# A change to a kernel

A Trainium2 kernel in Tile for eight cores. Each change is traced through the code before it is run; then its result is given, and at the end why.

## The inputs

From the reference program:

~~~python
D_MODEL = 1024
BATCH = 1
SEQ = 512
DEPTH = 1
GRID_W = 64
CTX_LEN = 256
MLA_HEADS = 8
QK_NOPE = 64
QK_ROPE = 32
QK_HEAD = QK_NOPE + QK_ROPE
V_HEAD = 64
Q_LORA = 256
KV_LORA = 128
AXIS_DIM = QK_ROPE // 2
ROPE_BASE = 10000.0
Q_BLOCK = 128
MLA_WIDTH = MLA_HEADS * V_HEAD
GMLP_GROUPS = 8
GMLP_GROUP_DIM = 64
GMLP_WIDTH = GMLP_GROUPS * GMLP_GROUP_DIM
CHUNK = 128
D_MIX = MLA_WIDTH + GMLP_WIDTH
KV_COLS = KV_LORA + QK_ROPE
Q_START = KV_COLS
U_START = KV_COLS + Q_LORA
V_START = U_START + GMLP_WIDTH
IN_COLS = V_START + GMLP_WIDTH
D_FF = 2816
N_MOD = 9
EPS = 1e-6
kernel_name = "hymba_mla_gmlp_macaron_dit_layer"
_drawn_inputs = setup_float32
def setup_float32(seed: int = 0) -> dict:
    key = jax.random.key(0)
    ks = jax.random.split(key, 26)
    f32 = jnp.float32
    def dense(k, shape, fan_in, gain=1.0):
        return jax.random.normal(k, shape, f32) * (gain * fan_in ** -0.5)
    def gain_vec(k, shape):
        return 1.0 + 0.02 * jax.random.normal(k, shape, f32)
    L = DEPTH
    return {
        "x": jax.random.normal(ks[0], (BATCH, SEQ, D_MODEL), f32),
        "c": jax.random.normal(ks[1], (BATCH, D_MODEL), f32),
        "ctx": jax.random.normal(ks[2], (BATCH, CTX_LEN, D_MODEL), f32),
        "c_ctx": jax.random.normal(ks[3], (D_MODEL,), f32),
        "w_ada": dense(ks[4], (L, D_MODEL, N_MOD * D_MODEL), D_MODEL, 0.5),
        "b_ada": 0.02 * jax.random.normal(ks[5], (L, N_MOD * D_MODEL), f32),
        "norm1_w": gain_vec(ks[6], (L, D_MODEL)),
        "ffn1_w1": dense(ks[7], (L, D_MODEL, D_FF), D_MODEL),
        "ffn1_w3": dense(ks[8], (L, D_MODEL, D_FF), D_MODEL),
        "ffn1_w2": dense(ks[9], (L, D_FF, D_MODEL), D_FF),
        "norm2_w": gain_vec(ks[10], (L, D_MODEL)),
        "w_in": dense(ks[11], (L, D_MODEL, IN_COLS), D_MODEL),
        "q_a_norm_w": gain_vec(ks[12], (L, Q_LORA)),
        "w_uq": dense(ks[13], (L, Q_LORA, MLA_HEADS * QK_HEAD), Q_LORA),
        "kv_a_norm_w": gain_vec(ks[14], (L, KV_LORA)),
        "w_ukv": dense(ks[15], (L, KV_LORA, MLA_HEADS * (QK_NOPE + V_HEAD)), KV_LORA),
        "q_norm_w": gain_vec(ks[16], (L, QK_HEAD)),
        "k_norm_w": gain_vec(ks[17], (L, QK_HEAD)),
        "v_norm_w": gain_vec(ks[18], (L, GMLP_GROUPS, GMLP_GROUP_DIM)),
        "w_s": dense(ks[19], (L, GMLP_GROUPS, CHUNK, CHUNK), CHUNK),
        "b_s": gain_vec(ks[20], (L, GMLP_GROUPS, CHUNK)),
        "w_out": dense(ks[21], (L, D_MIX, D_MODEL), D_MIX),
        "norm3_w": gain_vec(ks[22], (L, D_MODEL)),
        "ffn2_w1": dense(ks[23], (L, D_MODEL, D_FF), D_MODEL),
        "ffn2_w3": dense(ks[24], (L, D_MODEL, D_FF), D_MODEL),
        "ffn2_w2": dense(ks[25], (L, D_FF, D_MODEL), D_FF),
    }
def setup_float32(seed=0):
    import zlib
    import numpy as np
    out = dict(_drawn_inputs(seed))
    spreads = {}
    factors = {'ctx': 8.0,
     'c_ctx': 2.791,
     'b_ada': 2.837,
     'norm1_w': 8.0,
     'norm2_w': 8.0,
     'q_a_norm_w': 30.691,
     'w_uq': 2.962,
     'kv_a_norm_w': 35.809,
     'q_norm_w': 26.722,
     'k_norm_w': 30.375,
     'v_norm_w': 34.678,
     'b_s': 34.398,
     'norm3_w': 37.916}
    for name, (base, spread) in spreads.items():
        noise = np.random.default_rng([zlib.crc32(name.encode()), seed]).standard_normal(out[name].shape)
        drawn = base * np.exp(spread * noise) if base else spread * noise
        out[name] = __import__('jax').numpy.asarray(drawn.astype(out[name].dtype))
    for name, factor in factors.items():
        out[name] = (out[name] * factor).astype(out[name].dtype)
    return out
def setup_inputs():
    return {k: jnp.asarray(v).astype(jnp.bfloat16) for k, v in setup_float32(0).items()}
~~~

## The kernel

This version passes the check below.

~~~python
import numpy as np
import concourse.bass as bass
from concourse import mybir
BF = mybir.dt.bfloat16
F32 = mybir.dt.float32
FH = mybir.dt.float16
I32 = mybir.dt.int32
ALU = mybir.AluOpType
ACT = mybir.ActivationFunctionType
X = mybir.AxisListType.X
RG = [list(range(8))]
EPS = 1e-6
GSC = 1.0 / 64
RSS = 10.20185195878799
RSR, RSB, RSC = 2.5264356169986852, -1.675414360244762, 2.767891360046134
CORES = ("core_a", "core_b", "hbm")
def input_shard_spec():
    return {
        "ffn1_w1": (None, None, CORES),
        "ffn1_w3": (None, None, CORES),
        "ffn1_w2": (None, CORES, None),
        "ffn2_w1": (None, None, CORES),
        "ffn2_w3": (None, None, CORES),
        "ffn2_w2": (None, CORES, None),
        "w_uq": (None, None, CORES),
        "w_ukv": (None, None, CORES),
        "w_s": (None, CORES, None, None),
        "b_s": (None, CORES, None),
        "v_norm_w": (None, CORES, None),
    }
def rope_tables():
    rows = np.repeat(np.arange(8, dtype=np.float32), 64)
    cols = np.tile(np.arange(64, dtype=np.float32), 8)
    inv = (10000.0 ** (-np.arange(0, 16, 2, dtype=np.float32) / 16)).astype(np.float32)
    ar, ac = rows[:, None] * inv, cols[:, None] * inv
    ang = np.concatenate([ar, ar, ac, ac], axis=-1)
    sign = np.array(([-1.0] * 8 + [1.0] * 8) * 2, dtype=np.float32)
    cs = np.concatenate([np.cos(ang), np.sin(ang) * sign], axis=-1).astype(np.float32)
    return np.ascontiguousarray(cs.reshape(4, 128, 64).transpose(1, 0, 2))
PERM = [8 + i for i in range(8)] + list(range(8)) + [24 + i for i in range(8)] + [16 + i for i in range(8)]
SWAP = ((0, 8), (8, 0), (16, 24), (24, 16))
MT = [(0, 128), (128, 128), (256, 96)]
F = "fine"
def step(g):
    for v in g:
        if v is not F:
            return
def weave(main, *sides):
    for i, _ in enumerate(main):
        for start, g in sides:
            if i >= start:
                step(g)
def drain(*gens):
    live = list(gens)
    while live:
        live = [g for g in live if next(g, "end") != "end"]
def seq(*gens):
    for g in gens:
        yield from g
def pause(n):
    for _ in range(n):
        yield
def kernel(tc, ins, outs):
    nc = tc.nc
    with tc.manual_schedule(), \
            tc.sbuf_pool(name="sb", bufs=1) as sb, \
            tc.tile_pool(name="wk", bufs=2) as wk, \
            tc.tile_pool(name="dr", bufs=1, space=bass.MemoryType.DRAM) as dr, \
            tc.tile_pool(name="ps", bufs=2, space=bass.MemoryType.PSUM) as ps:
        body(tc, nc, ins, outs[0], sb, wk, dr, ps)
def body(tc, nc, ins, out, sb, wk, dr, ps):
    V, S, T, P, Q = nc.vector, nc.scalar, nc.tensor, nc.gpsimd, nc.sync
    def mk(name, shape, dt=BF):
        return sb.tile(shape, dt, name=name)
    def up_ps():
        return ps.tile([128, 2, 256], F32, tag="up", bufs=3, name="up")
    def dn_ps():
        return ps.tile([128, 512], F32, tag="dn", bufs=2, name="dn")
    def ms_ps(shape, dt=F32):
        return ps.tile(shape, dt, tag="ms", bufs=3, name="ms")
    mall1 = mk("mall1", [128, 8, 2, 2], F32)
    mall2 = mk("mall2", [128, 8, 7, 2], F32)
    rc1 = [[mk(f"rc1_{c}{t}", [128, 8, 128], FH) for t in range(2)] for c in range(3)]
    rc2 = [[mk(f"rc2_{c}{t}", [128, 8, 128]) for t in range(2)] for c in range(2)]
    rc3 = [mk(f"rc3_{c}", [128, 8, 128]) for c in range(4)]
    rc3 = [[t[:]] for t in rc3[:3]] + [[rc3[3][0:64], rc3[3][64:128]]]
    latA = [mk(f"latA{c}", [128, 2 if c == 0 else 4, 8, 32], FH) for c in range(3)]
    h2A = [mk(f"h2A{c}", [128, 8, 8, 32], FH) for c in range(2)]
    h3A = [[mk(f"h3A{c}{h}", [128, 8, 4, 32]) for h in range(2)] for c in range(2)]
    outS = [[mk(f"outS{c}{h}", [128, 512 if c == 3 else 1024]) for h in range(2 if c == 3 else 1)] for c in range(4)]
    rc3s = sum(rc3, [])
    shared = [mall1, mall2, *sum(rc1 + rc2 + h3A + outS, []), *latA, *h2A]
    ccm = tc.collective(replica_groups=RG, shared_outs=[t[:] for t in shared] + rc3s, sems=len(shared) + len(rc3s))
    cc = ccm.__enter__()
    slot = {id(t): s for t, s in zip(shared + rc3s, cc.sems)}
    def send(t, d, s, **kw):
        return cc.remote_dma_broadcast_einops(d, s, remote_sem=slot[id(t)], **kw)
    def arrive(t, n):
        cc.wait_inc(slot[id(t)], n, acquire=[t if any(t is a for a in rc3s) else t[:]])
    A2A = dict(rearrange="R (S p) (c e) -> S (c p) R e", sizes=dict(p=16, e=128))
    cvec = mk("cvec", [16, 128])
    nvec = mk("nvec", [24, 128])
    def ldvec(dst, i, n, q=Q):
        a = ins[n]
        a = a.rearrange("(o d) -> o d", o=1) if len(a.shape) == 1 else a
        q.dma_start(out=dst[i * 8:(i + 1) * 8, :], in_=a[0].rearrange("(t p) -> t p", p=128))
    xt = [mk(f"xt{c}", [128, 2, 1024]) for c in range(3)]
    xsrc = [ins["ctx"][0], ins["x"][0][0:256], ins["x"][0][256:512]]
    def ldx(c, ts=(0, 1)):
        for t in ts:
            Q.dma_start(out=xt[c][:, t, :], in_=xsrc[c].rearrange("(r t p) d -> t r p d", r=8, t=2)[t])
    ldx(0)
    ldvec(cvec, 0, "c", S)
    ldvec(cvec, 1, "c_ctx", S)
    tiny = mk("tiny", [1, 2], F32)
    V.memset(tiny[:], 0.0)
    def preload(func):
        S.activation(tiny[:, 1:2], tiny[:, 0:1], func)
    preload(ACT.Silu)
    spq = Q.partition_id()
    wada = ins["w_ada"][0].rearrange("(k p) f -> p k f", p=128)
    wa1 = mk("wa1", [128, 8, 256])
    wa2 = wk.tile([128, 8, 896], BF, tag="big", bufs=1, name="wa2")
    Q.dma_start(out=wa1[:], in_=wada[:, :, 0:2048].rearrange("p k (r f) -> r p k f", r=8)[bass.ds(spq, 1)].rearrange("r p k f -> (r p) k f"))
    bada1 = mk("bada1", [1, 256])
    bada2 = mk("bada2", [1, 896])
    Q.dma_start(out=bada1[:], in_=ins["b_ada"][:, 0:2048].rearrange("o (r f) -> r o f", r=8)[bass.ds(spq, 1)].rearrange("r o f -> (r o) f"))
    identf = mk("identf", [128, 128], F32)
    V.memset(identf[:], 1.0)
    P.affine_select(out=identf[:], in_=identf[:], compare_op=ALU.is_equal, fill=0.0, base=0, pattern=[[-1, 128]], channel_multiplier=1)
    for i, n in enumerate(["norm1_w", "norm2_w", "norm3_w"]):
        ldvec(nvec, i, n)
    w13 = [(mk("w1_1", [128, 8, 352])[:], mk("w3_1", [128, 8, 352])[:], mk("w2_1", [128, 3, 1024])[:])]
    def ldw(q, f, n):
        w = w13[f - 1][n]
        if n < 2:
            src = ins[f"ffn{f}_w{(1, 3)[n]}"][0].rearrange("(k p) f -> p k f", p=128)
            for k in (0, 4) if f == 2 else ():
                q.dma_start(out=w[:, k:k + 4], in_=src[:, k:k + 4])
            if f == 1:
                q.dma_start(out=w, in_=src)
        else:
            w2d = ins[f"ffn{f}_w2"][0]
            q.dma_start(out=w[:, 0:2, :], in_=w2d[0:256].rearrange("(k p) d -> p k d", p=128))
            q.dma_start(out=w[0:96, 2, :], in_=w2d[256:352])
    ldw(Q, 1, 0)
    scr = dr.tile([16, 1], F32, name="scr")
    gates = [0]
    def hold(ap):
        i = gates[0]
        gates[0] += 1
        Q.dma_start(out=scr[i:i + 1, :], in_=ap)
    ident = mk("ident", [128, 128])
    V.tensor_copy(ident[:], identf[:])
    identh = mk("identh", [128, 128], FH)
    V.tensor_copy(identh[:], identf[:])
    ones = mk("ones", [128, 64], FH)
    V.memset(ones[:], 1.0)
    warm = mk("warm", [128, 256], FH)
    V.memset(warm[:], 0.0)
    hilo = mk("hilo", [1, 2, 2])
    V.memset(hilo[:, :, 0:1], 1.0)
    V.memset(hilo[:, :, 1:2], 0.0)
    scf = mk("scf", [128, 2, 8], F32)
    sc = mk("sc", [128, 8, 2, 2])
    def rsqrt(xs, shape, tag):
        y, z, u, w = (wk.tile(shape, F32, tag=tag + c, name=tag + c) for c in "yzuw")
        V.tensor_scalar(y[:].bitcast(I32), xs.bitcast(I32), -0.5, float(0x5F3759DF - 2**31), ALU.mult, ALU.add)
        yield F
        if len(shape) == 2:
            for i in range(shape[1]):
                V.scalar_tensor_tensor(z[:, i:i + 1], y[:, i:i + 1], y[:, i:i + 1], xs[:, i:i + 1], ALU.mult, ALU.mult)
        else:
            V.tensor_tensor(z[:], y[:], y[:], ALU.mult)
            yield F
            V.tensor_tensor(z[:], z[:], xs, ALU.mult)
        yield F
        V.scalar_tensor_tensor(u[:], z[:], RSB, z[:], ALU.add, ALU.mult)
        V.scalar_tensor_tensor(w[:], z[:], -RSR, y[:], ALU.add, ALU.mult)
        yield F
        V.scalar_tensor_tensor(y[:], u[:], RSC, w[:], ALU.add, ALU.mult)
        yield F
        return y
    def fill(n, own=False, to=None):
        w = to[:, 0:256] if to is not None else dn_ps()[:, 0:256] if own else up_ps()[:, 0, :]
        for _ in range(n):
            T.matmul(w, identh[:], warm[:], start=True, stop=True)
    kT = mk("kT", [97, 768], FH)
    qT = mk("qT", [97, 512], FH)
    vaug = mk("vaug", [128, 6, 65])
    negm = mk("negm", [128, 4, 97])
    P.memset(kT[96:97, :], 1.0)
    P.memset(vaug[:], 1.0)
    P.memset(negm[:], 0.0)
    lats = [mk(f"lat{c}", [128, 2 if c == 0 else 4, 32], FH) for c in range(3)]
    for l in lats:
        P.memset(l[:], 0.0)
    pv = ms_ps([128, 40], BF)
    fill(2)
    T.transpose(pv[:, 0:16], cvec[:], ident[0:16, 0:16])
    S.activation(scf[:], pv[:, 0:16].rearrange("p (v t) -> p v t", v=2), ACT.Silu)
    scv = sc[:].rearrange("p t v h -> p v t h")
    V.tensor_copy(scv[:, :, :, 0], scf[:])
    V.tensor_tensor(scv[:, :, :, 1], scf[:], scv[:, :, :, 0], ALU.subtract)
    nw = mk("nw", [128, 3, 8], F32)
    mloc1 = mk("mloc1", [128, 2, 2], F32)
    mloc2 = mk("mloc2", [128, 7, 2], F32)
    def ada(n, w, b, dst, mall):
        pm = ms_ps([128, n, 2, 2])
        for i in range(n):
            for k in range(8):
                T.matmul(pm[:, i], w[:, k, i * 128:(i + 1) * 128], sc[:, k], start=(k == 0), stop=False)
            T.matmul(pm[:, i], b[:, i * 128:(i + 1) * 128], hilo[:], start=False, stop=True)
            if i % 2 == 1 and n > 2:
                yield
        V.tensor_reduce(dst[:], pm[:], X, ALU.add)
        arrive(mall, send(mall, mall[:].rearrange("p r m v -> p r (m v)"), dst[:].rearrange("p m v -> p (m v)"), repeat="R p f -> S p R f"))
        yield
    A1 = mk("A1", [128, 8, 2], F32)
    B1 = mk("B1", [128, 8, 2], F32)
    def mod(mall, i):
        return mall[:].rearrange("p r m v -> p (r m) v")[:, i * 8:(i + 1) * 8, :]
    held = []
    hT = [mk(f"hT{c}", [128, 8, 256], FH) for c in range(3)]
    xns = {}
    def pre_sq(ch):
        ss = wk.tile([128, 2], F32, tag="pss", name="pss")
        junk2 = wk.tile([128, 1024], BF, tag="part", bufs=4, name="junk2")
        d = 1 if ch == 0 else 0
        V.scalar_tensor_tensor(junk2[:], xt[ch][:, d, :], 1.0, xt[ch][:, d, :], ALU.mult, ALU.mult, accum_out=ss[:, d:d + 1])
        junk = wk.tile([128, 1024], BF, tag="pjunk", bufs=1, name="pjunk")
        S.activation(junk[:], xt[ch][:, 1 - d, :], ACT.Square, accum_out=ss[:, 1 - d:2 - d])
        return ss
    def pre_xn(ch, ss):
        m = wk.tile([128, 2], F32, tag="pm", name="pm")
        V.tensor_scalar(m[:], ss[:], RSS / 1024, RSS * EPS, ALU.mult, ALU.add)
        r = yield from rsqrt(m[:], [128, 2], "pn")
        yield
        xn = xt[ch][:].bitcast(FH)
        for t in range(2):
            V.tensor_scalar(xn[:, t, :], xt[ch][:, t, :], r[:, t:t + 1], None, ALU.mult)
        return xn
    def pre_tr(xn, q):
        pt = ms_ps([128, 4, 256], FH)
        for c in range(4):
            for t in range(2):
                T.transpose(pt[:, c, t * 128:(t + 1) * 128], xn[:, t, (q * 4 + c) * 128:(q * 4 + c + 1) * 128], identh[:])
        return pt
    def pre_mod(ch, pt, q, c):
        v, e = 1 if ch == 0 else 0, q * 4 + c
        if q:
            V.tensor_scalar(hT[ch][:, e, :], pt[:, c, :], A1[:, e, v:v + 1], B1[:, e, v:v + 1], ALU.mult, ALU.add)
        else:
            S.activation(hT[ch][:, e, :], pt[:, c, :], ACT.Identity, bias=B1[:, e, v:v + 1], scale=A1[:, e, v:v + 1])
    def pre(ch):
        ss = pre_sq(ch)
        if ch:
            yield from pause(2)
        xn = yield from pre_xn(ch, ss)
        if ch:
            yield from pause(2)
            for q in range(2):
                pt = pre_tr(xn, q)
                for c in range(4):
                    pre_mod(ch, pt, q, c)
                yield
        else:
            yield
            pts = [pre_tr(xn, q) for q in range(2)]
            yield
            for c in range(4):
                for q in range(2):
                    pre_mod(ch, pts[q], q, c)
    def part_mm(pd, lhs_list, w_list, n, js):
        last = len(lhs_list) - 1
        for j in js:
            T.matmul(pd, lhs_list[j], w_list[j][:, n * 512:(n + 1) * 512], start=(j == 0), stop=(j == last))
    def part_out(lhs_list, w_list, pt, n, act=True, up=False):
        pd = up_ps()[:].rearrange("p a b -> p (a b)") if up else dn_ps()[:]
        part_mm(pd, lhs_list, w_list, n, range(len(lhs_list)))
        if n == 0 or act:
            S.copy(pt[:, n * 512:(n + 1) * 512], pd)
        else:
            V.tensor_copy(pt[:, n * 512:(n + 1) * 512], pd)
    KORD = (0, 1, 4, 2, 5, 3, 6, 7)
    def ffn(f, rhs, dst, kouter=None, whole=False):
        w1, w3, w2 = w13[f - 1]
        dt = FH if f == 1 else BF
        gs = []
        pus = [up_ps() for _ in MT] if kouter else []
        if kouter:
            for i, k in enumerate(kouter):
                for pu, (m0, m) in zip(pus, MT):
                    T.matmul(pu[0:m, 0, :], w1[:, k, m0:m0 + m], rhs(k), start=(i == 0), stop=(i == 7))
                if i in (2, 5, 7):
                    yield
        for j, (m0, m) in enumerate(MT):
            pu = pus[j] if kouter else up_ps()
            for a, w in ((0, w1), (1, w3))[1 if kouter else 0:]:
                for k in range(8):
                    T.matmul(pu[0:m, a, :], w[:, k, m0:m0 + m], rhs(k), start=(k == 0), stop=(k == 7))
                if a == 0:
                    yield
            s = wk.tile([128, 256], F32, tag="silu", bufs=2, name="silu")
            S.activation(s[0:m, :], pu[0:m, 0, :], ACT.Silu)
            g = wk.tile([128, 256], dt, tag=f"g{j}", bufs=2, name=f"g{j}")
            V.scalar_tensor_tensor(g[0:m, :], pu[0:m, 1, :], GSC if f == 1 else 1.0, s[0:m, :], ALU.mult, ALU.mult)
            gs.append(g)
            held.append(s)
            yield
        for t in range(2):
            pt = wk.tile([128, 1024], dt, tag="part", bufs=4, name="part")
            inc, buf = 0, dst(t)
            lhs = [g[0:m, t * 128:(t + 1) * 128] for g, (_, m) in zip(gs, MT)]
            ws = [w2[0:m, j, :] for j, (_, m) in enumerate(MT)]
            if t == 0:
                pds = [dn_ps(), dn_ps()]
                for n in range(2):
                    part_mm(pds[n][:], lhs, ws, n, (0, 1))
                yield
            for n in range(2):
                if t == 0:
                    part_mm(pds[n][:], lhs, ws, n, (2,))
                    if f == 2 and n:
                        V.tensor_copy(pt[:, n * 512:(n + 1) * 512], pds[n][:])
                    else:
                        S.copy(pt[:, n * 512:(n + 1) * 512], pds[n][:])
                elif n and dst(0) is rc3[2]:
                    for h, pd in enumerate((dn_ps(), dn_ps())):
                        cs_ = slice(512 + 256 * h, 768 + 256 * h)
                        for j in range(3):
                            T.matmul(pd[:, 0:256], lhs[j], ws[j][:, cs_], start=(j == 0), stop=(j == 2))
                        (S.copy if h else V.tensor_copy)(pt[:, cs_], pd[:, 0:256])
                else:
                    part_out(lhs, ws, pt, n, up=n == 0)
                if f == 2:
                    bn = buf[n % len(buf)]
                    inc += send(bn, bn if len(buf) == 2 else bn[n * 64:(n + 1) * 64], pt[:, n * 512:(n + 1) * 512], **A2A)
                    if n == 1 or len(buf) == 2:
                        arrive(bn, inc)
                        inc = 0
                elif n == 1:
                    arrive(buf, send(buf, buf[:], pt[:], **A2A))
                if n or (t and not whole):
                    yield
    def ffn1(ch):
        return ffn(1, lambda k: hT[ch][:, k, :], lambda t: rc1[ch][t], KORD if ch == 0 else None, ch == 2)
    def ffn2(qc):
        return ffn(2, lambda k: h3A[qc][k // 4][:, :, k % 4, :].rearrange("e r (t p) -> e t r p", t=2), lambda t: rc3[2 * qc + t],
                   range(8) if qc == 0 else None)
    xg0 = pre(0)
    step(xg0)
    fill(11)
    drain(ada(2, wa1, bada1, mloc1, mall1))
    step(xg0)
    T.transpose(pv[:, 16:40], nvec[:], ident[0:24, 0:24])
    V.tensor_copy(nw[:], pv[:, 16:40].rearrange("p (m t) -> p m t", m=3))
    fill(5)
    hold(mloc1[0:1, 0, 0:1])
    ldw(Q, 1, 1)
    ldx(1)
    ldw(Q, 1, 2)
    Q.dma_start(out=wa2[:], in_=wada[:, :, 2048:9216].rearrange("p k (r f) -> r p k f", r=8)[bass.ds(spq, 1)].rearrange("r p k f -> (r p) k f"))
    Q.dma_start(out=bada2[:], in_=ins["b_ada"][:, 2048:9216].rearrange("o (r f) -> r o f", r=8)[bass.ds(spq, 1)].rearrange("r o f -> (r o) f"))
    ldx(2)
    wukv = mk("wukv", [128, 128])
    Q.dma_start(out=wukv[:], in_=ins["w_ukv"][0])
    wuq = mk("wuq", [128, 2, 96])
    Q.dma_start(out=wuq[:], in_=ins["w_uq"][0].rearrange("(k p) f -> p k f", p=128))
    nrm = mk("nrm", [128, 3])
    Q.dma_start(out=nrm[:, 0:1], in_=ins["kv_a_norm_w"].rearrange("o p -> p o"))
    Q.dma_start(out=nrm[:, 1:3], in_=ins["q_a_norm_w"].rearrange("o (k p) -> p (o k)", p=128))
    qkn = mk("qkn", [96, 2])
    Q.dma_start(out=qkn[:, 0:1], in_=ins["q_norm_w"].rearrange("o p -> p o"))
    Q.dma_start(out=qkn[:, 1:2], in_=ins["k_norm_w"].rearrange("o p -> p o"))
    qkw = mk("qkw", [128, 2, 32])
    Q.dma_start(out=qkw[:, 0, :], in_=ins["q_norm_w"][0:1, 64:96].to_broadcast([128, 32]))
    Q.dma_start(out=qkw[:, 1, :], in_=ins["k_norm_w"][0:1, 64:96].to_broadcast([128, 32]))
    ipn = np.zeros((32, 64), np.float32)
    ipn[np.arange(32), np.arange(32)] = 1
    ipn[np.array(PERM), 32 + np.arange(32)] = 1
    ipt = nc.inline_tensor(ipn, name="ipt")
    ipf = mk("ipf", [32, 64], F32)
    Q.dma_start(out=ipf[:], in_=ipt[:])
    cst = nc.inline_tensor(rope_tables(), name="ropetab")
    cs = mk("cs", [128, 4, 64], F32)
    Q.dma_start(out=cs[:], in_=cst[:])
    wv = mk("wv", [128, 64])
    Q.dma_start(out=wv[:], in_=ins["v_norm_w"][0].to_broadcast([128, 64]))
    bs = mk("bs", [128, 1])
    Q.dma_start(out=bs[:], in_=ins["b_s"][0].rearrange("o p -> p o"))
    wsn = mk("wsn", [128, 128])
    Q.dma_start(out=wsn[:], in_=ins["w_s"][0, 0])
    xres = mk("xres", [128, 6, 128])
    for j in range(6):
        v = (ins["ctx"][0] if j < 2 else ins["x"][0]).rearrange("(h r t p) (c e) -> h t r c p e", r=8, p=16, t=2, e=128)
        v = v[0 if j < 2 else j // 2 - 1, j % 2]
        Q.dma_start(out=xres[:, j, :], in_=v[bass.ds(spq, 1)].rearrange("r c p e -> (r c) p e"))
    bmt = nc.inline_tensor(np.kron(np.ones((8, 8), np.float32), np.eye(16, dtype=np.float32)), name="bmt")
    Bm = mk("Bm", [128, 128], F32)
    Q.dma_start(out=Bm[:], in_=bmt[:])
    step(xg0)
    V.scalar_tensor_tensor(A1[:], mod(mall1, 1), 1.0, nw[:, 0, :].unsqueeze(2).to_broadcast([128, 8, 2]), ALU.add, ALU.mult)
    V.tensor_copy(B1[:], mod(mall1, 0))
    drain(xg0)
    pr1, ada2 = pre(1), ada(7, wa2, bada2, mloc2, mall2)
    weave(ffn1(0), (2, pr1))
    drain(pr1)
    seln = np.zeros((2, 7, 8, 10, 8, 16), np.float16)
    for n, (v, i) in enumerate([(1, 0), (1, 2), (1, 1), (0, 0), (0, 2), (0, 1), (0, 5), (0, 4), (0, 3), (0, 6)]):
        for c in range(8):
            seln[v, i, c, n, c] = 1
    selt = nc.inline_tensor(seln.reshape(112, 10, 128), name="selt")
    sel = mk("sel", [112, 10, 128], FH)
    Q.dma_start(out=sel[:], in_=selt[:])
    win = ins["w_in"][0].rearrange("(k p) f -> p k f", p=128)
    wlat = mk("wlat", [128, 8, 416])
    wuv = mk("wuv", [128, 8, 2, 64])
    wo = mk("wo", [128, 1024])
    def mix_loads():
        hold(mloc2[0:1, 0, 0:1])
        Q.dma_start(out=wlat[:], in_=win[:, :, 0:416])
        win_uv = win[:, :, 416:1440].rearrange("p k (a r e) -> r p k a e", a=2, e=64)
        for a in range(2):
            Q.dma_start(out=wuv[:, :, a, :], in_=win_uv[bass.ds(spq, 1), :, :, a, :].rearrange("r p k e -> (r p) k e"))
        wod = ins["w_out"][0].rearrange("(a r e) d -> r a e d", a=2, e=64)
        for a in range(2):
            Q.dma_start(out=wo[a * 64:(a + 1) * 64, :], in_=wod[bass.ds(spq, 1), a].rearrange("r e d -> (r e) d"))
        yield
    def ffn2_loads():
        hold(MG[0:1, 0, 0:1])
        big = wk.tile([128, 8704], BF, tag="big", bufs=1, name="big2")
        w13.append((big[:, 0:2816].rearrange("p (k f) -> p k f", k=8), big[:, 2816:5632].rearrange("p (k f) -> p k f", k=8),
                    big[:, 5632:8704].rearrange("p (k f) -> p k f", k=3)))
        for n in range(3):
            ldw(Q, 2, n)
        yield
    MN = ["G1c", "A2c", "B2c", "G1x", "A2x", "B2x", "A3", "B3"]
    MG = mk("MG", [128, 8, 128], F32)
    CM = mk("CM", [128, 2, 7, 8], F32)
    CT = mk("CT", [112, 128], FH)
    def mods2():
        for v in range(2):
            P.tensor_copy(CM[:, v], mall2[:].rearrange("p r m v -> p (r m) v")[:, :, v].rearrange("p (i c) -> p i c", c=8))
        for i, n in ((2, 1), (5, 2)):
            P.tensor_scalar(CM[:, :, i, :], CM[:, :, i, :], 1.0, None, ALU.add)
            P.tensor_tensor(CM[:, :, i, :], CM[:, :, i, :], nw[:, n, :].unsqueeze(1).to_broadcast([128, 2, 8]), ALU.mult)
        P.tensor_scalar(CM[:, :, 0, :], CM[:, :, 0, :], 0.5 / GSC, None, ALU.mult)
        P.tensor_scalar(CM[:, 0, 6, :], CM[:, 0, 6, :], 0.5, None, ALU.mult)
        yield
        pc = ms_ps([112, 128])
        T.transpose(pc[:], CM[:].rearrange("p v i c -> p (v i c)"), identf[:])
        S.copy(CT[:], pc[:])
        yield
        yield from batch(0)
        yield from batch(1)
    def batch(b):
        pg = ms_ps([128, 4, 128])
        for i in range(4):
            T.matmul(pg[:, i, :], sel[:, 4 * b + i, :], CT[:], start=True, stop=True)
        S.copy(MG[:, 4 * b:4 * b + 4, :], pg[:])
        yield
    def gate_into(i, ws):
        for n in range(2):
            pg = up_ps()[:].rearrange("p a b -> p (a b)") if i == 0 else ms_ps([128, 512])[:]
            for c in range(4):
                T.matmul(pg[:, c * 128:(c + 1) * 128], sel[:, 8 + i, (4 * n + c) * 16:(4 * n + c) * 16 + 1].to_broadcast([112, 128]), CT[:], start=True, stop=True)
            S.copy(hT[0][:, 4 * i + 2 * n:4 * i + 2 * n + 2, :].rearrange("p a b -> p (a b)"), pg)
        for w in ws:
            P.tensor_tensor(w, w, hT[0][0:w.shape[0], 4 * i:4 * i + 4, :].rearrange("p a b -> p (a b)"), ALU.mult)
    def M(n):
        return MG[:, MN.index(n), :]
    def bc2(n):
        return M(n).unsqueeze(1).to_broadcast([128, 2, 128])
    x1 = [mk(f"x1_{c}", [128, 2, 128], F32) for c in range(3)]
    x2 = [mk(f"x2_{c}", [128, 2, 128], F32) for c in range(2)]
    h2 = [mk(f"h2_{c}", [128, 8, 32], FH) for c in range(3)]
    h3 = [mk(f"h3_{c}", [128, 8, 32]) for c in range(2)]
    def front(recv, idt, dst, gate, res, split=False):
        ss = wk.tile([128, 2], F32, tag="ss", name="ss")
        for t in range(2):
            pr = ms_ps([128, 128])
            for r in range(8):
                T.matmul(pr[:], idt[:], recv[t][:, r, :], start=(r == 0), stop=(r == 7))
            if gate:
                V.tensor_tensor(dst[:, t, :], pr[:], M(gate), ALU.mult)
                yield F
            V.tensor_tensor(dst[:, t, :], dst[:, t, :] if gate else pr[:], res[:, t, :], ALU.add)
            yield F
            junk = wk.tile([128, 128], BF, tag=f"junk{t}", name="junk")
            if t == 0:
                S.activation(junk[:], dst[:, t, :], ACT.Square, accum_out=ss[:, t:t + 1])
                if split:
                    yield
            else:
                V.scalar_tensor_tensor(junk[:], dst[:, t, :], 1.0, dst[:, t, :], ALU.mult, ALU.mult, accum_out=ss[:, t:t + 1])
        return ss
    def norm_T(x, ss, A, B, dst, dt, idt, fills=()):
        xa = wk.tile([128, 2, 128], F32, tag="xa", name="xa")
        V.tensor_tensor(xa[:], x, bc2(A), ALU.mult)
        yield from pause(2)
        if fills:
            fills[0]()
        pst = ms_ps([128, 2])
        T.matmul(pst[:], Bm[:], ss[:], start=True, stop=True)
        if fills:
            fills[1]()
        m = wk.tile([128, 2], F32, tag="m", name="m")
        V.tensor_scalar(m[:], pst[:], RSS / 1024, RSS * EPS, ALU.mult, ALU.add)
        yield F
        r = yield from rsqrt(m[:], [128, 2], "rn")
        hn = wk.tile([128, 2, 128], dt, tag="hn", name="hn")
        for t in range(2):
            V.scalar_tensor_tensor(hn[:, t, :], xa[:, t, :], r[:, t:t + 1], M(B), ALU.mult, ALU.add)
        yield from pause(2)
        for t in range(2):
            pt = ms_ps([128, 8, 16], dt)
            T.transpose(pt[:].rearrange("e c p -> e (c p)"), hn[:, t, :], idt[:])
            if t and fills:
                fills[2]()
            S.copy(dst[:, :, t * 16:(t + 1) * 16], pt[:])
        yield
    def owner1(ch):
        v = "c" if ch == 0 else "x"
        ss = yield from front(rc1[ch], identh, x1[ch], "G1" + v, xres[:, 2 * ch:2 * ch + 2, :], ch == 2)
        yield from norm_T(x1[ch][:], ss, "A2" + v, "B2" + v, h2[ch][:], FH, identh, fills=(lambda: fill(9), lambda: None, lambda: None) if ch == 2 else ())
        ms = [(0, 128)] + ([] if ch == 0 else [(160, 128), (288, 128)]) + [(128, 32)]
        pl = ms_ps([128, 4, 32])
        for i, (o, m) in enumerate(ms):
            for k in range(8):
                T.matmul(pl[0:m, i, :], wlat[:, k, o:o + m], h2[ch][:, k, :], start=(k == 0), stop=(k == 7))
        n = len(ms)
        V.tensor_copy(lats[ch][:, 0:n - 1, :], pl[:, 0:n - 1, :])
        V.tensor_copy(lats[ch][0:32, n - 1, :], pl[0:32, n - 1, :])
        arrive(latA[ch], send(latA[ch], latA[ch][:], lats[ch][:], repeat="R e m p -> S e m R p"))
        if ch == 1:
            yield
        if ch:
            arrive(h2A[ch - 1], send(h2A[ch - 1], h2A[ch - 1][:], h2[ch][:], repeat="R e c p -> S e c R p"))
        yield
    ip = mk("ip", [32, 64], FH)
    nrmf = mk("nrmf", [128, 3], F32)
    wukvn = mk("wukvn", [128, 128], FH)
    wuqn = mk("wuqn", [128, 2, 128], FH)
    qk96 = mk("qk96", [96, 2], F32)
    TQ = mk("TQ", [128, 4, 64], F32)
    TK = mk("TK", [128, 4, 64], F32)
    wvf = mk("wvf", [128, 64], F32)
    bsf = mk("bsf", [128, 1], F32)
    wsT = mk("wsT", [128, 128])
    mixT = mk("mixT", [128, 512])
    sgp = mk("sgp", [128, 4, 128])
    def small():
        P.tensor_copy(ip[:], ipf[:])
        P.tensor_copy(nrmf[:], nrm[:])
        P.tensor_scalar(wukvn[:], wukv[:], nrmf[:, 0:1], None, ALU.mult)
        P.memset(qk96[:], 1.0)
        P.tensor_copy(qk96[0:64, :], qkn[0:64, :])
        P.tensor_scalar(qk96[:, 0:1], qk96[:, 0:1], float(96 ** -0.5), None, ALU.mult)
        for k in range(2):
            P.tensor_scalar(wuqn[:, k, 0:96], wuq[:, k, :], nrmf[:, k + 1:k + 2], None, ALU.mult)
        for (d, s) in SWAP:
            P.tensor_copy(wuqn[:, :, 96 + d:104 + d], wuqn[:, :, 64 + s:72 + s])
    def tables():
        for i, tb in ((1, TK), (0, TQ)):
            wp = mk(f"wp{i}", [128, 64], F32)
            P.tensor_copy(wp[:, 0:32], qkw[:, i, :])
            for (d, s) in SWAP:
                P.tensor_copy(wp[:, 32 + d:40 + d], qkw[:, i, s:s + 8])
            P.tensor_tensor(tb[:], cs[:], wp[:].unsqueeze(1).to_broadcast([128, 4, 64]), ALU.mult)
            yield
        P.tensor_copy(wvf[:], wv[:])
        P.tensor_copy(bsf[:], bs[:])
        pw = ms_ps([128, 128], BF)
        T.transpose(pw[:], wsn[:], ident[:])
        S.copy(wsT[:], pw[:])
        yield
    small()
    ow0 = seq(ada2, mix_loads(), pause(2), mods2(), owner1(0))
    pr2 = pre(2)
    sml = tables()
    weave(ffn1(1), (0, ow0), (2, pr2))
    drain(pr2)
    def head(ch):
        q = ch > 0
        nm = 4 if q else 2
        la = latA[ch][:].rearrange("e m r p -> e m (r p)")
        sq = wk.tile([128, 3, 256], BF, tag="sqL", name="sqL")
        if q:
            P.tensor_tensor(sq[:, 0, :], la[:, 0, :], la[:, 0, :], ALU.mult)
            S.activation(sq[:, 1:3, :], la[:, 1:3, :], ACT.Square)
        else:
            S.activation(sq[:, 0, :], la[:, 0, :], ACT.Square)
        pk = dn_ps()
        kv = pk[:, 0:256].rearrange("p (t f) -> p t f", t=2)
        pe = pk[:, 256:384].rearrange("p (t f) -> p t f", t=2)
        if q:
            pq = up_ps()
        st = (pq[:, 1, 0:4] if q else pk[:, 384:388]).rearrange("p (j t) -> p j t", t=2)
        if q:
            qq = pq[:, 0, :].rearrange("p (t f) -> p t f", t=2)
        for t in range(2):
            sl = slice(t * 128, t * 128 + 128)
            T.matmul(kv[:, t, :], la[:, 0, sl], wukvn[:], start=True, stop=True)
            T.matmul(pe[:, t, :], la[0:32, nm - 1, sl], ip[:], start=True, stop=True)
            if q:
                for k in range(2):
                    T.matmul(qq[:, t, :], la[:, 1 + k, sl], wuqn[:, k, :], start=(k == 0), stop=(k == 1))
        if ch == 0:
            yield
        for t in range(2):
            sl = slice(t * 128, t * 128 + 128)
            T.matmul(st[:, 0, t:t + 1], sq[:, 0, sl], ones[:, 0:1], start=True, stop=True)
            if q:
                for k in range(2):
                    T.matmul(st[:, 1, t:t + 1], sq[:, 1 + k, sl], ones[:, 0:1], start=(k == 0), stop=(k == 1))
        kt = wk.tile([128, 2, 96], FH, tag="kt", name="kt")
        t1 = wk.tile([128, 2, 64], F32, tag="t1", name="t1")
        if q:
            qt = wk.tile([128, 2, 96], FH, tag="qt", name="qt")
            t2 = wk.tile([128, 2, 64], F32, tag="t2", name="t2")
        def rope():
            if q:
                V.tensor_tensor(t1[:], pe, TK[:, 2 * (ch - 1):2 * ch, :], ALU.mult)
                yield F
                V.tensor_tensor(t2[:], qq[:, :, 64:128], TQ[:, 2 * (ch - 1):2 * ch, :], ALU.mult)
                yield F
                V.tensor_tensor(t1[:, :, 0:32], t1[:, :, 0:32], t1[:, :, 32:64], ALU.add)
                yield F
                V.tensor_tensor(t2[:, :, 0:32], t2[:, :, 0:32], t2[:, :, 32:64], ALU.add)
                yield F
            else:
                V.tensor_tensor(t1[:, :, 0:32], pe[:, :, 0:32], qkw[:, 1, :].unsqueeze(1).to_broadcast([128, 2, 32]), ALU.mult)
        n = 4 if q else 3
        sm = wk.tile([128, 3, 2], F32, tag="sm", name="sm")
        XX = wk.tile([128, 4, 2], F32, tag="XX", name="XX")
        e = wk.tile([128, 6, 2], F32, tag="XE", name="XE")
        s2 = wk.tile([128, 2, 96], F32, tag="s2", name="s2")
        junk2 = wk.tile([128, 96], F32, tag="hjunk2", name="hjunk2")
        S.activation(s2[:, :, 0:64], kv[:, :, 0:64], ACT.Square)
        S.activation(s2[:, :, 64:96], pe[:, :, 0:32], ACT.Square)
        if q:
            for t in range(2):
                S.activation(junk2[:], qq[:, t, 0:96], ACT.Square, accum_out=sm[:, 2, t:t + 1])
        if q:
            yield
        for _ in rope():
            yield F
        V.tensor_reduce(sm[:, 0, :], s2[:, :, 0:64], X, ALU.add)
        V.tensor_reduce(sm[:, 1, :], s2[:, :, 64:96], X, ALU.add)
        yield F
        V.tensor_scalar(e[:, 0, :], st[:, 0, :], RSS / 128 / 96, RSS * EPS / 96, ALU.mult, ALU.add)
        yield F
        V.tensor_scalar(e[:, 5, :], sm[:, 1, :], RSS / 96, RSS * EPS, ALU.mult, ALU.add)
        yield F
        V.tensor_scalar(XX[:, 2, :], st[:, 0, :], RSS / 128, RSS * EPS, ALU.mult, ALU.add)
        yield F
        V.reciprocal(e[:, 1, :], e[:, 0, :])
        yield F
        if q:
            V.tensor_scalar(e[:, 3, :], st[:, 1, :], RSS * EPS / 256, RSS * EPS * EPS, ALU.mult, ALU.add)
            yield F
        V.scalar_tensor_tensor(e[:, 2, :], sm[:, 1, :], 96 * EPS, e[:, 0, :], ALU.add, ALU.mult)
        yield F
        V.tensor_tensor(e[:, 4, :], sm[:, 0, :], e[:, 1, :], ALU.mult)
        yield F
        V.scalar_tensor_tensor(XX[:, 0, :], sm[:, 0, :], RSS / 96, e[:, 2, :], ALU.mult, ALU.add)
        yield F
        V.scalar_tensor_tensor(XX[:, 1, :], e[:, 4, :], (RSS / 96) ** 2, e[:, 5, :], ALU.mult, ALU.add)
        yield F
        if q:
            V.scalar_tensor_tensor(XX[:, 3, :], sm[:, 2, :], RSS / 96, e[:, 3, :], ALU.mult, ALU.add)
            yield F
        yield
        Y = yield from rsqrt(XX[:, 0:n, :], [128, n, 2], f"rh{n}")
        def sc2(i, w):
            return Y[:, i, :].unsqueeze(2).to_broadcast([128, 2, w])
        V.tensor_tensor(kt[:, :, 0:64], kv[:, :, 0:64], sc2(0, 64), ALU.mult)
        yield F
        V.tensor_tensor(kt[:, :, 64:96], t1[:, :, 0:32], sc2(1, 32), ALU.mult)
        yield F
        if q:
            V.tensor_tensor(qt[:, :, 0:64], qq[:, :, 0:64], sc2(3, 64), ALU.mult)
            yield F
            V.tensor_tensor(qt[:, :, 64:96], t2[:, :, 0:32], sc2(3, 32), ALU.mult)
        yield from pause(2)
        pT = ms_ps([96, 2, 128], FH)
        for t in range(2):
            T.transpose(pT[:, t, :], kt[:, t, :], identh[:])
        S.activation(kT[0:96, ch * 256:(ch + 1) * 256], pT[:].rearrange("p t f -> p (t f)"), ACT.Copy, scale=qk96[:, 1:2])
        if q:
            pT2 = ms_ps([96, 2, 128], FH)
            for t in range(2):
                T.transpose(pT2[:, t, :], qt[:, t, :], identh[:])
            V.tensor_scalar(qT[0:96, (ch - 1) * 256:ch * 256], pT2[:].rearrange("p t f -> p (t f)"), qk96[:, 0:1], None, ALU.mult)
        V.tensor_tensor(vaug[:, 2 * ch:2 * ch + 2, 0:64], kv[:, :, 64:128], sc2(2, 64), ALU.mult)
        yield
    def gmlp(qc):
        ha = h2A[qc][:].rearrange("e c r p -> e c (r p)")
        uv = ms_ps([128, 2, 128])
        for t in range(2):
            for k in range(8):
                T.matmul(uv[:, t, :], ha[:, k, t * 128:t * 128 + 128], wuv[:, k, :, :].rearrange("p a e -> p (a e)"), start=(k == 0), stop=(k == 7))
        yield
        ge = wk.tile([128, 2, 128], F32, tag="ge", name="ge")
        S.activation(ge[:], uv[:], ACT.Gelu_apprx_tanh)
        s2 = wk.tile([128, 2, 64], F32, tag="gs2", name="gs2")
        S.activation(s2[:], ge[:, :, 64:128], ACT.Square)
        yield
        sm = wk.tile([128, 2], F32, tag="gsm", name="gsm")
        V.tensor_reduce(sm[:], s2[:], X, ALU.add)
        yield F
        V.tensor_scalar(sm[:], sm[:], RSS / 64, RSS * EPS, ALU.mult, ALU.add)
        yield F
        r = yield from rsqrt(sm[:], [128, 2], "rg")
        yield
        vn = wk.tile([128, 2, 64], BF, tag="vn", name="vn")
        for t in range(2):
            V.scalar_tensor_tensor(vn[:, t, :], ge[:, t, 64:128], r[:, t:t + 1], wvf[:], ALU.mult, ALU.mult)
            yield F
        sp = ms_ps([128, 2, 64])
        for t in range(2):
            T.matmul(sp[:, t, :], wsT[:], vn[:, t, :], start=True, stop=True)
        yield
        for t in range(2):
            V.scalar_tensor_tensor(sgp[:, 2 * qc + t, 64:128], sp[:, t, :], bsf[:], ge[:, t, 0:64], ALU.add, ALU.mult)
            yield F
    ow1, h0g = owner1(1), head(0)
    weave(ffn1(2), (0, ffn2_loads()), (0, sml), (0, ow0), (4, ow1))
    drain(ow0)
    h1g, g0g, g1g, o2g = head(1), gmlp(0), gmlp(1), owner1(2)
    step(h0g)
    step(o2g)
    step(ow1)
    drain(ow1)
    step(o2g)
    step(o2g)
    next(h0g)
    next(h0g)
    next(h0g)
    next(o2g)
    step(h1g)
    for _ in range(5):
        next(h0g)
        next(o2g)
        next(h0g)
    fill(6)
    step(o2g)
    step(o2g)
    preload(ACT.Gelu_apprx_tanh)
    for _ in range(4):
        next(h1g)
        next(h0g)
    next(h1g)
    step(o2g)
    drain(o2g)
    step(g0g)
    step(g0g)
    for _ in range(6):
        next(h1g)
        next(h0g, None)
    drain(h0g)
    fill(5, to=ms_ps([128, 256]))
    h2g = head(2)
    step(h1g)
    step(h1g)
    step(h1g)
    step(h2g)
    step(h1g)
    gate_into(0, [wo[:]])
    w2g = w13[1][2]
    gate_into(1, [w2g[:, 0, :], w2g[:, 1, :], w2g[0:96, 2, :]])
    step(g1g)
    step(g1g)
    preload(ACT.Exp)
    filler = ms_ps([128, 256])
    mxs = wk.tile([128, 4, 2], F32, tag="mxs", bufs=1, name="mxs")
    def scores_old(qc, t):
        i = 2 * qc + t
        p1 = ms_ps([128, 512]) if t else dn_ps()
        T.matmul(p1[:], qT[0:96, i * 128:(i + 1) * 128], kT[0:96, 0:512], start=True, stop=True)
        yield
        V.tensor_reduce(mxs[:, i, 0:1], p1[:], X, ALU.max)
    def scores_new(qc):
        p2 = up_ps()
        for t in range(2):
            i = 2 * qc + t
            T.matmul(p2[:, t, :], qT[0:96, i * 128:(i + 1) * 128], kT[0:96, 512:768], start=True, stop=True)
        yield
        V.tensor_reduce(mxs[:, 2 * qc:2 * qc + 2, 1], p2[:], X, ALU.max)
    def neg_max(qc):
        V.tensor_reduce(negm[:, 2 * qc:2 * qc + 2, 96:97], mxs[:, 2 * qc:2 * qc + 2, :], X, ALU.max, negate=True)
    def put_max(qc):
        pm = ms_ps([97, 2, 128])
        for t in range(2):
            T.matmul(pm[:, t, :], negm[:, 2 * qc + t, :], ident[:], start=True, stop=True)
        dst, src = qT[96:97, qc * 256:(qc + 1) * 256], pm[96:97].rearrange("p t f -> p (t f)")
        if qc == 0:
            S.copy(dst, src)
        else:
            V.tensor_copy(dst, src)
    pTs = [wk.tile([128, 6, 256], BF, tag="pT", name="pT") for _ in range(2)]
    def expo(qc, j):
        qs = slice(qc * 256, (qc + 1) * 256)
        pp = up_ps()
        for a in range(2):
            k = 2 * j + a
            T.matmul(pp[:, a, :], kT[:, k * 128:(k + 1) * 128], qT[:, qs], start=True, stop=True)
        S.activation(pTs[qc][:, 2 * j:2 * j + 2, :], pp[:], ACT.Exp)
    def values(qc):
        po = ms_ps([128, 2, 65])
        for t in range(2):
            for k in range(6):
                T.matmul(po[:, t, :], pTs[qc][:, k, t * 128:(t + 1) * 128], vaug[:, k, :], start=(k == 0), stop=(k == 5))
        yield
        rs = wk.tile([128, 2], F32, tag="rs", name="rs")
        V.reciprocal(rs[:], po[:, :, 64])
        yield F
        for t in range(2):
            V.tensor_scalar(sgp[:, 2 * qc + t, 0:64], po[:, t, 0:64], rs[:, t:t + 1], None, ALU.mult)
    def finish(qc):
        qs = slice(qc * 256, (qc + 1) * 256)
        pm = ms_ps([128, 2, 128], BF)
        for t in range(2):
            T.transpose(pm[:, t, :], sgp[:, 2 * qc + t, :], ident[:])
        yield
        V.tensor_copy(mixT[:, qs].rearrange("m (t r p) -> m r t p", t=2, r=8), pm[:].rearrange("m a (r t p) -> m (a r) t p", r=4, t=2))
        if qc == 0:
            fill(2)
    def project(qc):
        for t in range(2):
            pt = wk.tile([128, 1024], BF, tag="part", bufs=4, name="part")
            for n in range(2):
                part_out([mixT[:, (2 * qc + t) * 128:(2 * qc + t + 1) * 128]], [wo[:]], pt, n, act=qc == 1, up=n and qc == 0)
                yield F
            arrive(rc2[qc][t], send(rc2[qc][t], rc2[qc][t][:], pt[:], **A2A))
            yield
    def owner2(qc):
        ss = yield from front(rc2[qc], ident, x2[qc], None, x1[qc + 1], qc == 0)
        yield from norm_T(x2[qc][:], ss, "A3", "B3", h3[qc][:], BF, ident, fills=(lambda: None, lambda: (step(prj1), fill(9)), lambda: fill(3)) if qc == 0 else ())
        for h, buf in enumerate(h3A[qc]):
            arrive(buf, send(buf, buf[:].rearrange("e r c p -> e r (c p)"), h3[qc][:, 4 * h:4 * h + 4, :].rearrange("e c p -> e (c p)"), repeat="R p f -> S p R f"))
        yield
    so0, so1 = scores_old(0, 0), scores_old(0, 1)
    step(so0)
    step(so1)
    step(h2g)
    fill(10, to=filler)
    for _ in range(5):
        next(h2g)
        next(g0g)
    step(h2g)
    drain(so0)
    drain(so1)
    step(h2g)
    step(h2g)
    vals0 = values(0)
    sc0, sc1, sc2, sc3 = scores_new(0), scores_new(1), scores_old(1, 0), scores_old(1, 1)
    step(sc0)
    step(sc1)
    step(sc2)
    fill(4)
    drain(sc0)
    neg_max(0)
    put_max(0)
    step(sc3)
    drain(sc1)
    drain(sc2)
    drain(sc3)
    neg_max(1)
    expo(0, 0)
    fill(2, True)
    expo(0, 1)
    fill(3, True)
    put_max(1)
    expo(0, 2)
    fill(3, True)
    step(g0g)
    next(g0g)
    next(g0g)
    expo(1, 0)
    step(g0g)
    next(g1g)
    next(g1g)
    next(g0g)
    next(g0g)
    step(vals0)
    next(g1g)
    next(vals0)
    next(g1g)
    drain(vals0)
    expo(1, 1)
    fill(4)
    next(g1g)
    finish0 = finish(0)
    step(finish0)
    expo(1, 2)
    step(g1g)
    next(g1g)
    next(g1g)
    drain(finish0)
    step(g1g)
    drain(g1g)
    drain(project(0))
    preload(ACT.Silu)
    o20, o21 = owner2(0), owner2(1)
    drain(values(1))
    fill(4)
    drain(finish(1))
    prj1 = project(1)
    step(o20)
    step(prj1)
    step(o20)
    next(prj1)
    def owner3(i, h=0):
        qc, t = i // 2, i % 2
        n = len(rc3[i])
        ps_ = slice(h * 64, h * 64 + 128 // n)
        pr = ms_ps([128, 128])
        for r in range(8):
            T.matmul(pr[:], ident[ps_, :], rc3[i][h][:, r, :], start=(r == 0), stop=(r == 7))
        ob = wk.tile([128, 128], BF, tag="ob", name="ob")
        V.tensor_tensor(ob[ps_, :], pr[ps_, :], x2[qc][ps_, t, :], ALU.add)
        buf = outS[i][h]
        arrive(buf, send(buf, buf[:].rearrange("q (c e) -> q c e", e=128), ob[ps_, :], repeat="R (c p) e -> S (R p) c e", sizes=dict(p=16, e=128)))
        ov = out[0].rearrange("(h r t p) d -> h t r p d", r=8, t=2, p=16)[qc, t]
        Q.dma_start(out=ov[:, :, h * 512:h * 512 + 1024 // n], in_=buf[:])
        yield
    drain(o20)
    step(o21)
    fill(2)
    weave(ffn2(0), (0, o21))
    drain(o21)
    weave(ffn2(1), (1, owner3(0)), (3, owner3(1)))
    drain(owner3(2))
    drain(owner3(3))
    drain(owner3(3, 1))
    ccm.__exit__(None, None, None)
~~~

## The check

Each version is built for the chip and then run in the instruction-level simulator with its race detector on. The run must end, and the outputs must be finite and agree with the reference within bounds. A version can fail by a data race, a semaphore race, a deadlock, NaN or inf, wrong values, a read of memory that it has not written, or a refusal by the build. The simulator fills memory that was never written with NaN and refuses most reads of bytes that still belong to an earlier tile. Tile gives a tile its slot at its first write; tiles of one tag take their slots in the order in which the code first writes them, while other ready work may be reordered; a deadlock over slots is found when the kernel is built.

## Change 1, to the kernel above

~~~diff
--- before.py
+++ after.py
@@ -447,7 +447,7 @@
             P.tensor_tensor(CM[:, :, i, :], CM[:, :, i, :], nw[:, n, :].unsqueeze(1).to_broadcast([128, 2, 8]), ALU.mult)
         P.tensor_scalar(CM[:, :, 0, :], CM[:, :, 0, :], 0.5 / GSC, None, ALU.mult)
         P.tensor_scalar(CM[:, 0, 6, :], CM[:, 0, 6, :], 0.5, None, ALU.mult)
-        yield
+        yield from pause(2)
         pc = ms_ps([112, 128])
         T.transpose(pc[:], CM[:].rearrange("p v i c -> p (v i c)"), identf[:])
         S.copy(CT[:], pc[:])
@@ -692,8 +692,15 @@
             pT2 = ms_ps([96, 2, 128], FH)
             for t in range(2):
                 T.transpose(pT2[:, t, :], qt[:, t, :], identh[:])
-            V.tensor_scalar(qT[0:96, (ch - 1) * 256:ch * 256], pT2[:].rearrange("p t f -> p (t f)"), qk96[:, 0:1], None, ALU.mult)
-        V.tensor_tensor(vaug[:, 2 * ch:2 * ch + 2, 0:64], kv[:, :, 64:128], sc2(2, 64), ALU.mult)
+            if ch == 1:
+                V.tensor_scalar(qT[0:96, 0:256], pT2[:].rearrange("p t f -> p (t f)"), qk96[:, 0:1], None, ALU.mult)
+            else:
+                S.activation(qT[0:96, 256:512], pT2[:].rearrange("p t f -> p (t f)"), ACT.Copy, scale=qk96[:, 0:1])
+        if ch == 2:
+            for t in range(2):
+                S.activation(vaug[:, 4 + t, 0:64], kv[:, t, 64:128], ACT.Copy, scale=Y[:, 2, t:t + 1])
+        else:
+            V.tensor_tensor(vaug[:, 2 * ch:2 * ch + 2, 0:64], kv[:, :, 64:128], sc2(2, 64), ALU.mult)
         yield
     def gmlp(qc):
         ha = h2A[qc][:].rearrange("e c r p -> e c (r p)")
@@ -726,7 +733,7 @@
             V.scalar_tensor_tensor(sgp[:, 2 * qc + t, 64:128], sp[:, t, :], bsf[:], ge[:, t, 0:64], ALU.add, ALU.mult)
             yield F
     ow1, h0g = owner1(1), head(0)
-    weave(ffn1(2), (0, ffn2_loads()), (0, sml), (0, ow0), (4, ow1))
+    weave(ffn1(2), (0, sml), (0, ow0), (2, ffn2_loads()), (4, ow1))
     drain(ow0)
     h1g, g0g, g1g, o2g = head(1), gmlp(0), gmlp(1), owner1(2)
     step(h0g)
~~~

### Trace

1. The diff, in order.
 - `mods2`: the yield after the P work on `CM` becomes `pause(2)`. `pc` (tag "ms"), `CT` and both `batch` writes of `MG` come one trip later.
 - `head`, `qT` write: for `ch == 2`, columns 256:512 are written by S with `ACT.Copy` and a pointer scale. For `ch == 1`, V writes columns 0:256.
 - `head`, `vaug` write: for `ch == 2`, two S activations, one per t, replace one V multiply. PSUM `kv` (tag "dn") and `Y` are read.
 - The `ffn1(2)` weave: `ffn2_loads` moves from start 0, first in the list, to start 2, after `ow0`.

2. Is `MG` still written before `hold(MG[0:1, 0, 0:1])` and the `front` reads? `ffn1(1)` yields twice for each of three MT tiles (6), once after the early part of t=0, once at its n=1, and twice for t=1: 10 yields, so `ow0` gets 10 steps. `ada2` takes 4 (i=1,3,5 and the send), `mix_loads` 1, `pause(2)` 2. Step 8 does the `CM` work, step 9 is now the added pause, and step 10 makes `pc` and `CT`. Formerly step 10 was `batch(0)`. So `MG` columns 0..3 are now unwritten when the first weave ends.

3. The next weave has `ffn1(2)` with `whole=True`: 6+1+1+1 = 9 yields, i=0..8. At i=0 `ow0` runs `batch(0)` and at i=1 `batch(1)`. At i=2 `ow0` runs before `ffn2_loads` in the list, and it begins `owner1(0)`. The hold at i=2 therefore reads `MG` row 0, index 0, written by `S.copy(MG[:, 4 * b:4 * b + 4, :], pg[:])` at i=0. With the old start 0 and list position, the hold would have preceded that write; the move to start 2 removes this.

4. `owner1(0)` reads "G1c" (index 0), "A2c" (1) and "B2c" (2), all in batch 0. `owner1(1)` starts at i=4 and reads indices 3, 4 and 5; batch 1 was written at i=1. The later "A3" and "B3" are 6 and 7, also batch 1. `CT`, read by `batch` and `gate_into`, is written at step 10 of the earlier weave.

5. Does `w13[1]` exist in time? `w13.append` now runs at i=2. `ffn1(2)` uses `w13[0]`, and the first use of index 1 is `w2g = w13[1][2]`, well after. The scratch index of `hold` is still 2, below 16 rows. The "big" slot with bufs=1 held `wa2`; its last readers are the `ada2` matmuls of the first weave, all earlier in code order than the first load into `big2`. The Q instruction waits for an `MG` copy traced earlier, so no cycle closes there.

6. Could the shift overfill "ms" (bufs=3)? `pc` is filled and copied in one step, as is each `pg`. In the first weave `ada` holds `pm` during its first 4 steps, and `pre(2)`, starting at i=2, takes one `pt` at a time. `pc` at i=9 meets neither. In the second weave `tables` fills and copies `pw` inside one step, at i=2; `front` and `norm_T` read `pr`, `pst` and `pt` before yielding a non-F value. At most two are live at once.

7. The "wk" tags with bufs=2: `owner1(0)` makes `ss` and `xa` at i=2, `m`, the rn tiles and `hn` at i=4, transposes at i=6, and sends `latA[0]` at i=7. `owner1(1)` is at i=4 for `ss` and `xa`, at i=6 for `hn`, at i=8 for its transposes. No tag needs a third slot: `owner1(2)` starts after `drain(ow0)`, and by then the tiles of `owner1(0)` have had their last reads. Its send at i=7 still precedes the first `step(h0g)`, which reads `latA[0]`.

8. Send order: the `latA[0]` broadcast moves from i=6 to i=7, after the `rc1[2][0]` send that comes before the main yield of i=7. Can increments mix? `slot[id(t)]` gives each buffer its own semaphore, each `arrive` takes the count returned by its own send or sends, and all cores trace the same order. No wait gains a second source.

9. The S write of `qT`: output [96, 256] FH in SBUF, input `pT2` [96, 2, 128] flattened to [96, 256] in PSUM, scale `qk96[:, 0:1]` fp32 [96, 1]. The Trainium skill's ScalarE page has ACTIVATE compute func(scale*in+bias) with per-partition pointer scales and with PSUM inputs allowed. Column 0 of `qk96` is the one carrying 96**-0.5, the same factor as V used. For `ch == 1`, `0:256` equals `(ch - 1) * 256:ch * 256`; for `ch == 2` it is 256:512. `head(0)` has no q branch. Values are equal.

10. The S write of `vaug`: output [128, 64] bf16 at blocks 4 and 5, matching `2 * ch:2 * ch + 2`; input `kv[:, t, 64:128]`, [128, 64]. The scale `Y[:, 2, t:t + 1]` is [128, 1] fp32, from a `Y` of [128, 4, 2]; that is the element `sc2(2, 64)` broadcast. Column 64 keeps the memset 1.0 for the sum. `Y` is finished by V in `rsqrt` before; the same-tile dependency gives S a wait on V.

11. Bank sharing: V read `kv` for `kt` and now S reads the same bank. The PSUM page makes two engines on one bank and quadrant a collision, reads included. Tile serializes same-bank pairs of two engines within a tensor, and `pk` is one tile, so the V and S reads cannot overlap. `pT2` is written by T, then read by S alone.

12. Does the later release of `pk` by S block a slot? "dn" has 2: `scores_old(0, 0)` and `head(2)` hold both while `fill(10, to=filler)` avoids the tag. The S reads sit in the same final `h2g` step where V's did, before `expo` and `fill(2, True)` take dn tiles. Each S instruction there waits only on V or T work traced earlier. `pq` is released by V reads as before.

13. Consumers: `scores_old(1, 0)`, `scores_old(1, 1)`, `scores_new(1)` and `expo(1, ...)` read `qT` columns 256:512 after the last `step(h2g)`; `values(0)` and `values(1)` read `vaug` after it too. `put_max` writes row 96 only, disjoint from rows 0:96. The function `Copy` is among the filler functions of every table set, so the Exp preload costs nothing in correctness.

14. Weighing: every moved or re-engined access has its producer earlier in the code and a tracked dependency. The riskiest is the `MG` read in `ffn2_loads`, closed by `(2, ffn2_loads())` placed after `(0, ow0)`, with `batch(0)` at i=0. The forecast is a pass.

Verdict before the run: it passes the check (chance of passing: 95 in 100).

### Result

The version passed the check.

## Why change 1 passed

A near version read memory that it had not written, or went out of bounds:

~~~text
concourse.bass_interp.WorkerFailure: Worker process crashed during simulation: 1 (exit code 1), 2 (exit code 1), 3 (exit code 1), 4 (exit code 1), 5 (exit code 1), 6 (exit code 1), 7 (exit code 1), 8 (exit code 1)
Worker 1 raised RuntimeError: Attempt to read data for sbuf tensor MG_483 (id: 112) accessed memory that's uninitialized
(The other workers' errors are in this exception's `raised`, and on stderr.)
~~~

From that version to this one:

~~~diff
--- before.py
+++ after.py
@@ -734,5 +734,5 @@
             yield F
     ow1, h0g = owner1(1), head(0)
-    weave(ffn1(2), (0, ffn2_loads()), (0, sml), (0, ow0), (4, ow1))
+    weave(ffn1(2), (0, sml), (0, ow0), (2, ffn2_loads()), (4, ow1))
     drain(ow0)
     h1g, g0g, g1g, o2g = head(1), gmlp(0), gmlp(1), owner1(2)
~~~

The order of `ffn2_loads` and `batch(0)` is where this could most easily have broken. `hold(MG[0:1, 0, 0:1])` reads `MG`, and `batch(0)` first writes that element by `S.copy(MG[:, 4 * b:4 * b + 4, :], pg[:])`.

The added pause uses one of the ten steps that `ffn1(1)` gives `ow0`. Four go to `ada2`, one to `mix_loads`, two to its pause, and three to `mods2`, the last making `CT`. `batch(0)` therefore falls to i=0 of the `ffn1(2)` weave and `batch(1)` to i=1. In the kernel before the change `batch(0)` was the tenth step, so `(0, ffn2_loads())` came after it.

The near version has the pause but keeps `(0, ffn2_loads())` first in the list, so at i=0 the hold is issued ahead of `batch(0)`. Its message names tensor `MG_483` as uninitialized, and the two versions differ only in that weave line. The message does not name the reading instruction, but the hold is the only read of `MG` that the differing line moves; every other read of `MG` stands at the same trip in both versions, and the repaired version passed.

`(2, ffn2_loads())` keeps this version right: the read comes two trips after the write. The deciding rule comes from the code and the message: Tile orders a read behind writes issued earlier, not one issued later. `owner1(0)` starts at i=2, after both batches.

On a chip. No chip run of this version is shown, and a pass in the simulator leaves that open.

The trace in hindsight. Steps 2 and 3 decided it: ten trips, `CT` on the tenth, `batch(0)` at i=0, hold at i=2. Step 3 also predicted the near version's fault from the old start and list position.

Step 5 is false at "the first use of index 1 is `w2g = w13[1][2]`": `ldw(Q, 2, n)` reads `w13[f - 1][n]`, index 1, inside `ffn2_loads`. That read follows `w13.append` in the same generator, so it is safe.

Step 12 is false at "before `expo` and `fill(2, True)` take dn tiles": `expo` takes its tile from `up_ps()`, and the first dn tile after the last `step(h2g)` is that of `scores_old(1, 0)`, in `step(sc2)`. That step too comes after the S reads of `kv` in code order, so the conclusion stands.

The result settles, for the simulator and the build, the doubts over slots and the moved `latA[0]` send, which recounts to i=7 from i=6. The passing version has no second fault that the trace named.

To carry over. When a pause is added to a generator that a weave steps, recount the trips of that weave and the next, and check that each read in another side generator is still issued after the write that moved.
